# A change to a kernel

A Trainium2 kernel in Tile. Each change is traced through the code before it is run; then its result is given, and at the end why.

## The inputs

From the reference program:

~~~python
D_MODEL = 1024
BATCH = 1
SEQ = 512
DEPTH = 2
GRID_W = 64
CTX_LEN = 256
N_EVEN = (DEPTH + 1) // 2
N_ODD = DEPTH // 2
MLA_HEADS = 8
MLA_Q_RANK = 384
MLA_KV_RANK = 256
MLA_NOPE = 64
MLA_ROPE = 32
MLA_V = 64
MLA_QK = MLA_NOPE + MLA_ROPE
GQA_HEADS = 8
GQA_KV_HEADS = 2
GQA_DIM = 64
EVEN_SPLITS = (MLA_Q_RANK, MLA_KV_RANK, MLA_ROPE, GQA_HEADS * GQA_DIM,
               GQA_KV_HEADS * GQA_DIM, GQA_KV_HEADS * GQA_DIM)
EVEN_IN = sum(EVEN_SPLITS)
EVEN_MIX = MLA_HEADS * MLA_V + GQA_HEADS * GQA_DIM
MLSTM_HEADS = 8
MLSTM_QK = 64
MLSTM_V = 128
MLSTM_CONV = 3
MLSTM_CHUNK = 64
ODD_SPLITS = (2 * MLSTM_HEADS * MLSTM_QK, MLSTM_HEADS * MLSTM_V, MLSTM_HEADS * MLSTM_V, 4 * MLSTM_HEADS)
ODD_IN = sum(ODD_SPLITS)
D_FF = 2816
FFN_CONV = 3
Q_BLOCK = 128
ROPE_THETA = 10000.0
EPS = 1e-6
CHUNK = 64
N_A_LAYERS = DEPTH // 2
N_B_LAYERS = DEPTH - N_A_LAYERS
D_RNN = D_MODEL
N_LRU_BLOCKS = 8
LRU_BLOCK = D_RNN // N_LRU_BLOCKS
CONV_WIDTH = 4
LRU_C = 8.0
N_HEADS = 8
def setup_inputs(seed=0):
    out = dict(first_inputs(seed))
    for name, value in second_inputs(seed + 1).items():
        if name != "x":
            out[name + "_2"] = value
    return out
def setup_inputs(seed=0):
    import zlib
    import numpy as np
    out = dict(_drawn_inputs(seed))
    spreads = {}
    factors = {'norm1_g': 3.262,
     'ffn_conv_b': 7.068,
     'mla_qa_g': 8.0,
     'mla_kva_g': 7.062,
     'mla_q_g': 8.0,
     'mla_k_g': 8.0,
     'gqa_q_g': 8.0,
     'gqa_k_g': 8.0,
     'ml_conv_b': 7.579,
     'ml_out_g': 2.991,
     'ffn1_norm_2': 4.966,
     'ffn2_norm_2': 5.804,
     'mix_norm_2': 3.497,
     'rec_b_a_2': 8.0,
     'rec_b_x_2': 8.0,
     'kv_norm_2': 4.44,
     'k_norm_2': 8.0,
     'q_norm_2': 8.0,
     'lambda_q1_2': 6.787,
     'lambda_q2_2': 12.041,
     'sub_norm_2': 131.707}
    for name, (base, spread) in spreads.items():
        noise = np.random.default_rng([zlib.crc32(name.encode()), seed]).standard_normal(out[name].shape)
        drawn = base * np.exp(spread * noise) if base else spread * noise
        out[name] = __import__('jax').numpy.asarray(drawn.astype(out[name].dtype))
    for name, factor in factors.items():
        out[name] = (out[name] * factor).astype(out[name].dtype)
    return out
~~~

## The kernel

This version passes the check below. Parts that the changes do not touch are left out, as marked.

~~~python
import math
from contextlib import ExitStack
import numpy as np
import concourse.bacc as _bacc
import concourse.bass as bass
import concourse.tile as tile
from concourse import mybir
from concourse.bass_utils import run_bass_kernel_spmd
from concourse.masks import make_identity
F32 = mybir.dt.float32
F32R = mybir.dt.float32r
AF = mybir.ActivationFunctionType
# ... lines 13 to 16 left out
P = 128
D = 1024
NK = 8
T = 512
TC = 256
TT = T + TC
DFF = 2816
NFF = 22
EPS = 1e-6
NF = DFF // P
GROUPS = ((0, 6), (6, 6), (12, 5), (17, 5))
# ... lines 28 to 36 left out
def colblock(w, c0, n=P):
    return w[:, c0:c0 + n].rearrange("(k p) n -> p k n", p=P)
class Stream:
    def __init__(self, nc, pool, nst, nhl):
        self.nc, self.pool, self.nst, self.nhl = nc, pool, nst, nhl
        self.req, self.i, self.nd, self.ns = [], 0, 0, 0
        self.st, self.hl = {}, {}
    def add(self, key, ap, raw=False):
        self.req.append((key, ap, raw))
# ... lines 46 to 48 left out
        t = self.pool.tile([P, 1024], F32, tag="ws", bufs=self.nst, name=f"ws{j}")
# ... lines 50 to 58 left out
        h = self.pool.tile([P, 1024], F32R, tag="wh", bufs=self.nhl, name=f"wh{j}")
        l = self.pool.tile([P, 1024], F32R, tag="wl", bufs=self.nhl, name=f"wl{j}")
        self.nc.scalar.activation(h[:, :n], t[:, :n], AF.Copy)
        self.nc.vector.tensor_tensor(l[:, :n], t[:, :n], h[:, :n], ALU.subtract)
        self.hl[j] = tuple(z[:, :n].rearrange("p (a b) -> p a b", b=b) for z in (h, l))
# ... lines 64 to 80 left out
    def get(self, key, held=0):
        i = self.i
        assert self.req[i][0] == key, (self.req[i][0], key)
        self.i += 1
        self.advance(i, held)
        return self.hl.pop(i)
class Kernel:
    def __init__(self, tc, I, es):
        self.tc, self.nc, self.I, self.es = tc, tc.nc, I, es
        nc = self.nc
        self.cp = es.enter_context(tc.tile_pool(name="cp", bufs=1))
        self.wp = es.enter_context(tc.tile_pool(name="wp", bufs=1))
# ... lines 93 to 99 left out
        self.ws = Stream(nc, self.wp, 3, 4)
        self.ada_plan, self.ada_run = [], []
    def nm(self, s="t"):
        self.uid += 1
        return f"{s}_{self.uid}"
    def pool(self, name, side=None):
        s = ExitStack()
        p = s.enter_context(self.tc.tile_pool(name=name, bufs=1, side=side))
        return s, p
    def psum(self, **bufs):
        if self.psx is not None:
            self.psx.close()
        self.psx = ExitStack()
        self.ps = self.psx.enter_context(self.tc.tile_pool(name=self.nm("ps"), bufs=1, space=PSUM))
        self.pbufs = bufs or dict(E=1, M=2)
    def bank(self, tag):
        p, n = (self.ps2, 2) if tag == "D" else (self.ps, self.pbufs[tag])
        return p.tile([P, 2, 512] if tag in "DET" else [P, 512], F32, tag=tag, bufs=n, name=self.nm(tag))
    def dbl(self):
        self.nd += 1
        return self.bank("E" if "E" in self.pbufs and self.nd % 3 == 0 else "D")
    def mps(self):
        return self.bank("M")
    def tmp(self, n, dt=F32, tag=None, bufs=2):
        return self.tp.tile([P, n], dt, tag=tag or f"t{n}", bufs=bufs, name=self.nm("t"))
    def consts(self):
# ... lines 126 to 128 left out
        self.ones = cp.tile([P, P], F32, name="ones")
# ... lines 130 to 132 left out
    def vectors(self):
# ... lines 134 to 139 left out
        for name, n in VECS:
# ... lines 141 to 146 left out
            done = 0
# ... lines 148 to 171 left out
    def v(self, name, i, n=1):
        o = self.vo[name] + i
        return self.VC[:, o:o + n]
    def mm3(self, out, w, k, x, sl, start, stop, nk):
        nc = self.nc
        wh, wl = w
        xh, xl = x
# ... lines 179 to 181 left out
    def split(self, hi, lo, src, eng="v", scale=None):
        nc = self.nc
        if scale is None:
            nc.scalar.activation(hi, src, AF.Copy)
            (nc.vector if eng == "v" else nc.gpsimd).tensor_tensor(lo, src, hi, ALU.subtract)
        else:
            nc.scalar.activation(hi, src, AF.Copy, scale=scale)
            nc.vector.scalar_tensor_tensor(lo, src, scale, hi.bitcast(F32), ALU.mult, ALU.subtract)
    def fm(self, outs, w, x, nk=NK, k0=0, kw=0, first=True, last=True):
        nc = self.nc
        wh, wl = w
        xh, xl = x
        for k in range(nk):
            a = first and k == 0
            z = last and k == nk - 1
            for o, s in outs:
                nc.tensor.matmul(o, wh[:, kw + k], xh[:, k0 + k, s], start=a, stop=False)
            for o, s in outs:
# ... lines 200 to 209 stand in the diff
            nc.scalar.activation(acc, x, AF.Square)
            return
        t = self.tmp(T, tag="sq")
        nt = x.shape[-1]
        nc.scalar.activation(t[:, :nt], x, AF.Square)
        (nc.vector if last else nc.gpsimd).tensor_tensor(acc, acc, t[:, :nt], ALU.add)
    def rcols(self, acc, nt, eps=EPS, dim=D):
        nc = self.nc
        q = self.mps()
        for t in range(nt):
            nc.tensor.matmul(q[:, 2 * t:2 * t + 2], acc[:, t * P:(t + 1) * P], self.ones[:, :2],
                             start=True, stop=True)
        m = self.tmp(8, tag="rc")
        nc.vector.tensor_scalar(m[:, :nt], q[:, :2 * nt].rearrange("p (t u) -> p t u", u=2)[:, :, 0],
                                1.0 / dim, eps, ALU.mult, ALU.add)
        r = self.tmp(8, tag="rr", bufs=4)
        nc.gpsimd.tensor_tensor(r[:, :nt], m[:, :nt], self.mhalf[:, :nt], ALU.pow)
        return r
    def diag(self, r, nt):
        d = self.tmp(TT, tag="diag", bufs=1)
        dv = d[:, :nt * P].rearrange("p (t q) -> p t q", q=P)
        self.nc.vector.tensor_tensor(dv, self.ident.unsqueeze(1).to_broadcast([P, nt, P]),
                                     r[:, :nt].unsqueeze(2).to_broadcast([P, nt, P]), ALU.mult)
        return d
    def rbcast(self, d, nt, out):
# ... lines 235 to 237 left out
    def acts512(self):
        p = self.p512
        return (p.tile([P, NK, T], F32R, tag="ah", bufs=2, name=self.nm("ah")),
                p.tile([P, NK, T], F32R, tag="al", bufs=2, name=self.nm("al")))
    class Deferred:
        pass
    def deferred(self, gname, g0, eps=EPS):
# ... lines 245 to 247 left out
        d.eps = eps
        d.acc = self.p512.tile([P, T], F32, tag="acc", bufs=1, name=self.nm("acc"))
        d.rB = None
        return d
    def feed(self, d, n, stats=True):
        g = self.v(d.g[0], d.g[1] + n)
        self.split(d.x[0][:, n], d.x[1][:, n], self.xT[:, n], scale=g)
        if stats:
            self.sq_acc(d.acc, self.xT[:, n], n, n == NK - 1)
# ... lines 257 to 262 left out
    def stat2(self, d):
        d.rB = self.p512.tile([P, T], F32, tag="rB", bufs=1, name=self.nm("rB"))
        self.rbcast(d.dg, 4, d.rB)
    def plan_swiglu(self, key, wg, wu, wd):
        for gi, (m0, nm) in enumerate(GROUPS):
# ... lines 268 to 273 left out
    def plan_down(self, key, gi, wd):
        m0, nm = GROUPS[gi]
        for n in range(NK):
            self.ws.add((key, "d", gi, n), colblock(wd[m0 * P:(m0 + nm) * P], n * P))
    def down512(self, key, gi, hs, scale, on_x=None):
        nc = self.nc
        m0, nm = GROUPS[gi]
        for n in range(NK):
            wh, wl = self.ws.get((key, "d", gi, n))
            q = self.mps()
            for k in range(nm):
                hh, hl = hs[m0 + k]
# ... lines 286 to 296 left out
                self.hp.tile([P, w], F32R, tag="hl", bufs=n, name=self.nm("hl")))
    def swiglu(self, key, d, on_x):
        nc = self.nc
        hs = {}
        sl = slice(0, T)
        for gi, (m0, nm) in enumerate(GROUPS):
# ... lines 303 to 322 left out
    def nat(self, key, nreq, x, tiles, outs, off=0, hooks={}, ada=0):
        nc = self.nc
        xh, xl = x
        for j in range(nreq):
            if j in hooks:
                hooks[j]()
            wh, wl = self.ws.get((key, j))
# ... lines 330 to 339 left out
    def plan_nat(self, key, w, c0, n, kc, hooks={}, ada=0):
        nk = w.shape[0] // P
# ... lines 342 to 346 left out
    def rec_consts(self):
# ... lines 348 to 350 left out
        y, w, s, s2, acc, e = t
# ... lines 352 to 370 left out
        I, ws = self.I, self.ws
# ... lines 372 to 385 left out
    def plan_wout(self, key, w):
        for j in range(4):
            self.ws.add((key, 0, j), w[j * 256:(j + 1) * 256, 0:512].rearrange("(k p) n -> p k n", p=P))
        for n in range(4, NK):
            self.ws.add((key, n), colblock(w, n * P))
    def wout_k(self, key, x, k):
        nc = self.nc
        if k == 0:
            self.wo = [d[:, i] for d in (self.bank("D"), self.bank("D")) for i in range(2)]
        if k % 2 == 0:
            self.ww = self.ws.get((key, 0, k // 2))
        wh, wl = (w[:, k % 2] for w in self.ww)
        xh, xl = x
        for n in range(4):
            s = slice(n * P, (n + 1) * P)
# ... lines 401 to 413 stand in the diff
        sl = slice(0, T)
        R = rp.tile([P, NK, T], F32, name="R")
        X = rp.tile([P, NK, T], F32, name="X")
        def gates(m):
            w = (self.ws.get(("ra", m)), self.ws.get(("rx", m), 1))
            q = self.dbl()
            for i in range(2):
                self.fm([(q[:, i], sl)], w[i], self.rx_hl[m % 2], nk=1)
            nc.scalar.activation(R[:, m], q[:, 0], AF.Sigmoid, bias=self.v("rec_b_a_2", m))
            g = self.tmp(T, tag="tb")
            nc.scalar.activation(g, q[:, 1], AF.Sigmoid, bias=self.v("rec_b_x_2", m))
            nc.gpsimd.tensor_tensor(X[:, m], X[:, m], g, ALU.mult)
        xh = [rp.tile([P, 1, T], F32R, name=f"rxh{i}") for i in range(2)]
        xl = [rp.tile([P, 1, T], F32R, name=f"rxl{i}") for i in range(2)]
        self.rx_hl = list(zip(xh, xl))
        for m in range(NK):
# ... lines 430 to 441 left out
            cw = [self.v("rec_conv_w_2", 8 * j + m) for j in range(4)]
# ... lines 443 to 449 left out
        A = p5.tile([P, NK, T], F32, tag="al", bufs=2, name="A")
# ... lines 451 to 468 left out
        hl = self.acts512()
# ... lines 470 to 478 left out
        def evac(n, q):
            nc.vector.tensor_tensor(self.xT[:, n], q, self.xT[:, n], ALU.add)
            on_x(n)
# ... lines 482 to 485 left out
    def bcast(self, ap, n, name, pool=None):
        t = (pool or self.cp).tile([P, n], F32, name=name)
        self.nc.gpsimd.dma_start(t, ap.partition_broadcast(P))
        return t
    def rope_loads(self, pool, cname, sname, n, nt, name):
        C = pool.tile([P, nt, n], F32, name=name + "C")
# ... lines 492 to 495 left out
    def rope_gain(self, tabs, gain, blocks):
        nc = self.nc
        C, S = tabs
        nt, n = C.shape[1], C.shape[2]
# ... lines 500 to 509 left out
    def rope(self, out, src, C, S, blocks, tag, out2=None):
# ... lines 511 to 522 left out
    def headms(self, src, h, n, ss, tag="sq", bufs=2):
# ... lines 524 to 533 left out
        I = self.I
# ... lines 535 to 541 left out
    def kv(self, d):
        nc, I = self.nc, self.I
        es, kp = self.pool("kp", "right")
# ... lines 545 to 547 left out
        C, S = self.rope_tables(kp, "rope2_c", "rope2_s", gk, 64, 4, 1, "kr2")
# ... lines 549 to 574 left out
        nc, cp, I = self.nc, self.cp, self.I
# ... lines 576 to 593 left out
        I = self.I
# ... lines 595 to 597 left out
    def diff(self, d, on_x):
        nc, I = self.nc, self.I
        p5 = self.p512
        es, ap = self.pool("ap", "right")
        Q = p5.tile([P, 8, 4, P], F32, tag="al", bufs=2, name="dfQ")
# ... lines 603 to 620 left out
        C, S = self.rope_tables(ap, "rope2_c", "rope2_s", gq, 64, 4, 1, "qr2")
        r2 = ap.tile([P, 4], F32, name="r2")
        r8 = ap.tile([P, 4], F32, name="r8")
        late = [None]
# ... lines 625 to 646 left out
        hl = self.acts512()
        units = [(h, i) for h in range(8) for i in range(4)]
        U = [dict(W=(i + 1) * P) for h, i in units]
# ... lines 650 to 700 left out
        def piece(h, p, b):
            if p == 0:
                q = st[h]["q"] = ap.tile([P, 2, T], F32R, tag="qs", bufs=2, name=self.nm("qs"))
            for t in range(4):
                src = Q[:, h, t] if p == 0 else kn[h][:, t, p - 1].rearrange("p u e -> p (u e)")
# ... lines 706 to 729 left out
            nc.vector.tensor_reduce(ss[:, :4], st[h].pop("sq"), AX.X, ALU.add)
# ... lines 731 to 745 left out
        def first(p):
# ... lines 747 to 749 left out
        for h in range(2):
# ... lines 751 to 757 left out
            for t in range(4):
                q = Q[:, h * 4:h * 4 + 4, t]
                src = o[t].rearrange("p (h n) -> p h n", n=P)
# ... lines 761 to 769 left out
        late[0] = None
        load(2)
        self.psum(A=1, B=2, V=1)
# ... lines 773 to 786 left out
        def evac(n, q):
            nc.vector.tensor_tensor(self.xT[:, n], q, self.xT[:, n], ALU.add)
            on_x(n)
# ... lines 790 to 792 left out
    def ada_consts(self):
# ... lines 794 to 801 left out
        self.A = [cp.tile([P, 48, 2], F32, name=f"ada{i}") for i in range(2)]
# ... lines 803 to 809 left out
    def plan_ada(self, n):
        for i in range(min(n, len(self.ada_plan))):
            layer, piece, h, j = self.ada_plan.pop(0)
# ... lines 813 to 816 left out
    def ada(self, n, flush=True):
        nc = self.nc
        for i in range(n):
            if not self.ada_run or self.ws.req[self.ws.i][0] != ("ada",) + self.ada_run[0]:
                return
            layer, piece, h, j = self.ada_run.pop(0)
# ... lines 823 to 838 left out
    def ada_flush(self):
        nc = self.nc
        for layer, piece, h, row in self.pending:
# ... lines 842 to 844 left out
            i = piece * 8 + h * 4
            b = self.v("ada_b", layer * 48 + i, 4)
            nc.vector.tensor_tensor(self.A[layer][:, i:i + 4], q[:, 0:8].rearrange("p (j u) -> p j u", u=2),
                                    b.unsqueeze(2).to_broadcast([P, 4, 2]), ALU.add)
        self.pending = []
    def mod(self, layer, piece, n, who):
        i = piece * 8 + n
        return self.A[layer][:, i, who:who + 1]
    def scale_cols(self, layer, piece, gname, name):
        t = self.cp.tile([P, 8, 2], F32, name=name)
        g = self.v(gname, layer * 8, 8).unsqueeze(2).to_broadcast([P, 8, 2])
# ... lines 856 to 875 stand in the diff
        wu, wd = I["ffn_w_up"][layer], I["ffn_w_down"][layer]
        for gi, (m0, nm) in enumerate(GROUPS):
            for m in range(m0, m0 + nm):
                for i, kk in enumerate(("cg", "cu")):
                    self.ws.add((kk, layer, m), colblock(wu, i * DFF + m * P))
                    if 0 < m < NF - 1:
                        self.plan_ada(1)
                if m == m0 and gi:
                    self.plan_down(("cf", layer), gi - 1, wd)
        self.plan_down(("cf", layer), 3, wd)
    def conv3(self, out, src, w, b, n):
        nc = self.nc
# ... lines 888 to 894 stand in the diff
        W = TT if ctx else T
        key = ("cf", layer)
        for gi, (m0, nm) in enumerate(GROUPS):
            for m in range(m0, m0 + nm):
                q = self.dbl()
                if ctx:
                    c = [self.mps() for i in range(1 if m else 2)]
                    c = [c[i % len(c)][:, i * TC:(i + 1) * TC] for i in range(2)]
                jobs = []
                for i, kk in enumerate(("cg", "cu")):
# ... lines 905 to 917 stand in the diff
                self.conv3(a[:, lat], q[:, 0], cw, cb, T)
                if ctx:
                    self.conv3(a[:, cs], c[0], cw, cb, TC)
                nc.scalar.activation(a[:, :W], a[:, :W], AF.Silu)
                nc.vector.tensor_tensor(a[:, lat], a[:, lat], q[:, 1], ALU.mult)
                if ctx:
                    nc.vector.tensor_tensor(a[:, cs], a[:, cs], c[1], ALU.mult)
# ... lines 925 to 951 stand in the diff
    def plan_start(self):
        self.ada_jobs((0, 1, 0), (0, 0, 0), (0, 1, 1), (0, 0, 1), (0, 2), (0, 4), (0, 3))
        self.plan_ada(8)
    def start(self, x, raw, pool):
# ... lines 956 to 959 left out
        def sq(t):
            h = raw[:, t].rearrange("p (u n) -> p u n", u=2)
            s0, s1 = self.tmp(T, tag="sq"), self.tmp(T, tag="ta")
            nc.scalar.activation(s0, h[:, 0], AF.Square, accum_out=ss[:, t, 0:1])
# ... lines 964 to 981 left out
    def start_half(self, x, raw, h):
# ... lines 983 to 988 left out
        ts = {}
# ... lines 990 to 996 left out
        def parts(i):
            self.split(x[0][:, 4 * h + i], x[1][:, 4 * h + i], ts.pop(i))
        self.pipeline(4, ((0, affine), (1, parts)))
    def plan_attn(self):
        I = self.I
# ... lines 1002 to 1018 left out
    def pipeline(n, stages, tail=None):
        for u in range(n + max(l for l, _ in stages)):
            for lag, f in stages:
                if 0 <= u - lag < n:
                    f(u - lag)
            if tail is not None and u >= n:
                tail(u - n)
# ... lines 1026 to 1037 left out
    def attn(self):
        nc, I = self.nc, self.I
# ... lines 1040 to 1042 left out
        esO, pO = self.pool("attO", "right")
# ... lines 1044 to 1052 left out
        M = pM.tile([P, 6, 384], F32, name="rawM")
        es7, p7 = self.pool("p7", "left")
        x = (p7.tile([P, NK, TT], F32R, name="x7h"), p7.tile([P, NK, TT], F32R, name="x7l"))
# ... lines 1056 to 1129 left out
        esg, pg = self.pool("attg", "left")
# ... lines 1131 to 1156 left out
                qs = pg.tile([P, 2, TT], F32R, tag="qs", bufs=2, name=self.nm("qs"))
# ... lines 1158 to 1201 left out
        def run(prep, scores, value, sc, c0):
# ... lines 1203 to 1205 left out
            U = [dict(W=768 if t < 4 else 256) for h, t in units]
# ... lines 1207 to 1286 left out
        Q = pN.tile([P, 6, 8, 96], F32, name="mq")
# ... lines 1288 to 1290 left out
        late = None
        for t in range(6):
# ... lines 1293 to 1295 left out
            for k in range(3):
                wh, wl = w[k][0][:, 0], w[k][1][:, 0]
# ... lines 1298 to 1309 left out
            late = lambda t=t, r8=r8: nc.vector.tensor_scalar(scM[:, t], r8, 96.0 ** -0.5, None, ALU.mult)
# ... lines 1311 to 1319 left out
        late = None
        for t in range(6):
            b = self.dbl()
            s = slice(t * P, (t + 1) * P)
            for k in range(2):
                wh, wl = w[k][0][:, 0], w[k][1][:, 0]
                for i in range(2):
                    cs = slice(i * 512, (i + 1) * 512)
# ... lines 1328 to 1333 left out
            sq = self.tmp(512, tag="sq")
            nc.scalar.activation(sq[:, 0:32], kr, AF.Square, accum_out=sr[:, 0:1])
            sq = self.tmp(512, tag="sq")
# ... lines 1337 to 1347 left out
            else:
                nc.vector.tensor_tensor(kp, krv, g_mk[:, 64:96].unsqueeze(1), ALU.mult)
            if late is not None:
                late()
            def late(t=t, r8=r8, kp=kp, bv=bv):
                nc.vector.tensor_tensor(K[:, t, :, 0:64], bv[:, :, 0], r8.unsqueeze(2).to_broadcast([P, 8, 64]),
                                        ALU.mult)
                nc.gpsimd.tensor_tensor(K[:, t, :, 64:96], kp.to_broadcast([P, 8, 32]),
                                        r8.unsqueeze(2).to_broadcast([P, 8, 32]), ALU.mult)
        late()
        esL.close()
        esm, pm = self.pool("attm", "right")
        run(prep_m, scores_m, lambda h, j: V[:, j, h], scM, 0)
        esm.close()
# ... lines 1362 to 1368 stand in the diff
        xh = ph.tile([P, NK, TT], F32R, name="aoxh")
        xl = ph.tile([P, NK, TT], F32R, name="aoxl")
        for t in range(6):
            b = self.dbl().rearrange("p a b -> p (a b)")
            for n in range(NK):
                nc.tensor.transpose(b[:, n * P:(n + 1) * P], self.O[:, t, n * P:(n + 1) * P], self.ident)
            o = slice(t * P, (t + 1) * P)
# ... lines 1376 to 1391 stand in the diff
        for t in range(6):
            w = self.ws.get(("x1", t))[:, 0]
            q = self.dbl().rearrange("p a b -> p (a b)")
            for n in range(NK):
                nc.tensor.transpose(q[:, n * P:(n + 1) * P], w[:, n * P:(n + 1) * P], self.ident)
            o = self.xT[:, :, t * P:(t + 1) * P] if t < 4 else self.cT[:, :, (t - 4) * P:(t - 3) * P]
            qv = q.rearrange("p (n s) -> p n s", s=P)
            if t % 2:
                nc.vector.tensor_copy(o, qv)
            else:
                nc.scalar.activation(o, qv, AF.Copy)
    def plan_mlstm(self, ada=()):
# ... lines 1404 to 1412 stand in the diff
            ws.add(("mo", c), colblock(w, 2048 + c * P))
        self.plan_wout("mw", I["ml_w_out"][0])
    def ml_gates(self, x, pg):
        nc, I = self.nc, self.I
        R = 40
        st = []
        w = self.ws.get(("mg",))
        for i in range(2):
            g = pg.tile([P, 8, 104], F32R, name=f"mgw{i}")
            nc.scalar.activation(g, self.ones.unsqueeze(1)[:, :, 0:104].to_broadcast([P, 8, 104]), AF.Copy, scale=0.0)
            for r, c in ((0, 8), (32, 24), (64, 0), (96, 16)):
                nc.scalar.activation(g[:, :, r:r + 8], w[i][:, :, c:c + 8].bitcast(F32), AF.Copy)
            st.append(g)
        q = self.dbl()
        self.fm([(q[0:104, 0], slice(0, T)), (q[0:104, 1, :TC], slice(T, TT))], st, x)
        bias = pg.tile([P, 2], F32, name="mgb")
# ... lines 1429 to 1439 left out
        nc.scalar.activation(e, e, AF.Ln, bias=1.0)
# ... lines 1441 to 1449 left out
        tot, m0 = pg.tile([R, 1], F32, name="mgt"), pg.tile([R, 1], F32, name="mgm0")
# ... lines 1451 to 1457 left out
        R4 = pg.tile([P, T], F32, name="mgR4")
# ... lines 1459 to 1463 left out
        nc.gpsimd.dma_start(self.Ud[0, :, 0:TC], U[0:8, T:])
        nc.gpsimd.dma_start(self.Ud[0, :, TC:], U[0:8, 0:T])
        nc.gpsimd.dma_start(self.Ud[1, :, 0:T], U[32:40, 0:T])
        nc.gpsimd.dma_start(self.Ud[1, :, T:], U[32:40, T:])
        return R4
    def ml_cols(self, R4, pool):
        nc = self.nc
        b = self.mps()
        for t in range(4):
            nc.tensor.transpose(b[:, t * P:(t + 1) * P], R4[:, t * P:(t + 1) * P], self.ident)
        bv = b.rearrange("p (t r) -> p t r", r=P)
        self.nM = pool.tile([P, 4, 40], F32, name="mlnM")
# ... lines 1476 to 1482 stand in the diff
        self.qd = self.dp.tile([4, P, T], F32, name="mqd")
        self.kd = self.dp.tile([4, P, TT], F32, name="mkd")
# ... lines 1485 to 1513 stand in the diff
            for t in range(6):
                v = pi.tile([P, 512], F32, tag="mvn", bufs=2, name=self.nm("mvn"))
                if t % 2:
                    nc.vector.tensor_copy(v, o[t])
                else:
# ... lines 1519 to 1526 stand in the diff
        units = [(h, j) for h in range(8) for j in range(4)]
        U = [dict(c=TC + P * j, Wf=TC + P * (j + 1), Wb=P * (4 - j) + TC) for h, j in units]
        def til(shape, tag, bufs, dt=F32, pool=None):
            return (pool or mp).tile(shape, dt, tag=tag, bufs=bufs, name=self.nm(tag))
        def load(h):
# ... lines 1532 to 1535 left out
            s["kf"] = self.tmp(TT, tag="ca", bufs=3)
# ... lines 1537 to 1588 left out
        def M(u):
# ... lines 1590 to 1609 left out
        def Tr(u):
# ... lines 1611 to 1613 left out
            for t in range(6):
                src = f[:, t * P:(t + 1) * P] if t <= j + 2 else b[:, (t - j - 2) * P:(t - j - 1) * P]
# ... lines 1616 to 1651 left out
        def at(k, f, dh=0):
# ... lines 1653 to 1657 left out
        for c in range(8):
            q = self.dbl()[:, 0]
            w = self.ws.get(("mo", c))
            if c in ahead:
                ahead[c]()
            if c == 7:
                dms = [self.ws.spare(t) for t in ("wh", "wl")]
                masks(0)
            self.fm([(q, slice(0, T))], w, x)
            v = self.tmp(T, tag="tb")
            nc.scalar.activation(v, q, AF.Sigmoid)
            nc.gpsimd.dma_start(self.od[c], v)
# ... lines 1670 to 1677 stand in the diff
        self.pipeline(len(units), ((3, CpA), (4, Ev), (-2, decay), (0, at(0, keysH, 1)), (0, at(1, queriesH, 1)),
                                   (10, last(n6h)), (5, last(n2)), (0, M), (0, at(1, keysL, 1)),
                                   (0, at(2, queriesL, 1)), (8, last(n3)), (12, last(n6l)), (1, R),
# ... lines 1681 to 1694 stand in the diff
        def plan_sw(key, f, layer):
            self.plan_swiglu(key, I[f % "gate"][layer], I[f % "up"][layer], I[f % "down"][layer])
        self.plan_start()
        self.plan_attn()
        self.plan_cffn(0, ada=((0, 5), (1, 1), (1, 0), (1, 2), (1, 4)))
# ... lines 1700 to 1709 left out
        esO = self.attn()
        def openx():
            self.px = es.enter_context(tc.tile_pool(name="px", bufs=1))
            self.xT = self.px.tile([P, NK, T], F32, name="xT")
# ... lines 1714 to 1741 stand in the diff
        ffn(lambda: self.swiglu("a", d, lambda n: self.feed(d2, n)))
        d3 = self.deferred("ffn2_norm_2", 0)
        self.rec(d2, lambda n: self.feed(d3, n))
        d4 = self.deferred("kv_norm_2", 0)
        d5 = self.deferred("ffn1_norm_2", 8)
        d5.acc = d4.acc
        def both(n):
            self.feed(d4, n)
            self.feed(d5, n, False)
        ffn(lambda: self.swiglu("b", d3, both))
# ... lines 1752 to 1754 left out
        ffn(lambda: self.swiglu("c", d5, lambda n: self.feed(d6, n)))
        d7 = self.deferred("ffn2_norm_2", 8)
        self.diff(d6, lambda n: self.feed(d7, n))
        ffn(lambda: self.swiglu("d", d7, None))
        for t in range(4):
            for h in range(2):
                q = self.mps()
                for n in range(4):
                    nc.tensor.transpose(q[:, n * P:(n + 1) * P], self.xT[:, h * 4 + n, t * P:(t + 1) * P], self.ident)
                o = self.tmp(T, tag="ta" if h else "tb")
                if h:
                    nc.vector.tensor_copy(o, q)
# ... lines 1767 to 1810 stand in the diff
    a = ang.astype(np.float64)
    return np.cos(a).astype(np.float32), (np.sin(a) * sg).astype(np.float32)
def axial(n_tokens, rot):
    rows = n_tokens // 64
# ... lines 1815 to 1819 left out
    return cos_sin(np.concatenate([ar, ar, ac, ac], axis=-1), np.concatenate([-np.ones(nf), np.ones(nf)] * 2))
def const_inputs():
    ang = np.arange(T, dtype=np.float32)[:, None] * inv_freq(np.arange(0, 64, 2), 64)[None, :]
    c2, s2 = cos_sin(np.concatenate([ang, ang], axis=-1), np.concatenate([-np.ones(32), np.ones(32)]))
# ... lines 1824 to 1852 left out
~~~

## The check

Each version is built for the chip and then run in the instruction-level simulator with its race detector on. The run must end, and the outputs must be finite and agree with the reference within bounds. A version can fail by a data race, a semaphore race, a deadlock, NaN or inf, wrong values, a read of memory that it has not written, or a refusal by the build. The simulator fills memory that was never written with NaN and refuses most reads of bytes that still belong to an earlier tile. Tile gives a tile its slot at its first write; tiles of one tag take their slots in the order in which the code first writes them, while other ready work may be reordered; a deadlock over slots is found when the kernel is built.

## Change 1, to the kernel above

~~~diff
--- before.py
+++ after.py
@@ -200,10 +200,13 @@
                 nc.tensor.matmul(o, wh[:, kw + k], xl[:, k0 + k, s], start=False, stop=False)
             for o, s in outs:
                 nc.tensor.matmul(o, wl[:, kw + k], xh[:, k0 + k, s], start=False, stop=z)
-    def fm_side(self, jobs, x, nk=NK):
-        for k in range(nk):
-            for outs, w in jobs:
-                self.fm(outs, w, x, 1, k, k, k == 0, k == nk - 1)
+    def fm_side(self, jobs, x, hook):
+        for p in range(len(jobs[0][0])):
+            for k in range(NK):
+                if p == 0 and k == NK // 2:
+                    hook()
+                for outs, w in jobs:
+                    self.fm(outs[p:p + 1], w, x, 1, k, k, k == 0, k == NK - 1)
     def sq_acc(self, acc, x, n, last):
         nc = self.nc
         if n == 0:
@@ -401,13 +404,16 @@
             nc.tensor.matmul(self.wo[n], wh[:, s], xh[:, k], start=k == 0, stop=False)
             nc.tensor.matmul(self.wo[n], wh[:, s], xl[:, k], start=False, stop=False)
             nc.tensor.matmul(self.wo[n], wl[:, s], xh[:, k], start=False, stop=k == NK - 1)
-    def wout_end(self, key, x, evac):
+    def wout_end(self, key, x, evac, last_two=None):
         for n in range(4):
             evac(n, self.wo[n])
-        for n in range(4, NK):
+        for n in range(4, NK - 2 if last_two else NK):
             q = self.mps()
             self.fm([(q, slice(0, T))], self.ws.get((key, n)), x)
             evac(n, q)
+        if last_two:
+            w = [self.ws.get((key, n), n - NK + 2) for n in (NK - 2, NK - 1)]
+            last_two(lambda i, s, q: self.fm([(q, s)], w[i], x))
     def rec(self, d, on_x):
         nc, tc = self.nc, self.tc
         es, rp = self.pool("rp", "right")
@@ -856,20 +862,42 @@
         self.nc.vector.scalar_tensor_tensor(t, self.A[layer][:, piece * 8:piece * 8 + 8], 1.0, g, ALU.add, ALU.mult)
         return t
     def parts(self, ctx):
-        r = [(0, slice(0, T), self.xT)]
+        r = [(0, slice(0, T), lambda n: self.xT[:, n])]
         if ctx:
-            r.append((1, slice(T, TT), self.cT))
+            r.append((1, slice(T, TT), lambda n: self.cT[:, n]))
         return r
-    def mod_sq(self, acc, n, ctx):
-        nc = self.nc
-        for who, s, x in self.parts(ctx):
-            if n == 0:
-                nc.scalar.activation(acc[:, s], x[:, n], AF.Square)
-            else:
-                w = s.stop - s.start
-                t = self.tmp(T, tag="sq")
-                nc.scalar.activation(t[:, :w], x[:, n], AF.Square)
-                (nc.vector if n == NK - 1 else nc.gpsimd).tensor_tensor(acc[:, s], acc[:, s], t[:, :w], ALU.add)
+    def halves(self, ctx):
+        if ctx:
+            return self.parts(True)
+        return [(0, s, lambda n, s=s: self.xT[:, n, s]) for s in (slice(0, TC), slice(TC, T))]
+    def add_to(self, part, n, q, layer, piece):
+        who, s, x = part
+        self.nc.vector.scalar_tensor_tensor(x(n), q, self.mod(layer, piece, n, who), x(n), ALU.mult, ALU.add)
+    def mod_sq(self, part, n):
+        nc = self.nc
+        who, s, x = part
+        acc = self.acc[:, s]
+        if n == 0:
+            nc.scalar.activation(acc, x(n), AF.Square)
+            return
+        w = s.stop - s.start
+        t = self.tmp(T, tag="sq")
+        nc.scalar.activation(t[:, :w], x(n), AF.Square)
+        (nc.vector if n == NK - 1 else nc.gpsimd).tensor_tensor(acc, acc, t[:, :w], ALU.add)
+    def last_two(self, ctx, mm, add, mid, on_x):
+        qs = []
+        for p, part in enumerate(self.halves(ctx)):
+            w = part[1].stop - part[1].start
+            for i in range(2):
+                q = (self.mps() if p else self.bank("D")[:, 0])[:, :w]
+                mm(i, part[1], q)
+                qs.append((part, NK - 2 + i, q))
+            if p:
+                mid()
+            for part, n, q in qs:
+                add(part, n, q)
+                on_x(part, n)
+            qs = []
     def plan_cffn(self, layer, ada=()):
         self.ada_jobs(*ada)
         I = self.I
@@ -888,7 +916,7 @@
         nc.scalar.activation(out, src, AF.Identity, bias=b, scale=w[1])
         nc.vector.scalar_tensor_tensor(out[:, 1:n], src[:, 0:n - 1], w[0], out[:, 1:n], ALU.mult, ALU.add)
         nc.vector.scalar_tensor_tensor(out[:, 0:n - 1], src[:, 1:n], w[2], out[:, 0:n - 1], ALU.mult, ALU.add)
-    def cffn(self, layer, x, ctx, on_x):
+    def cffn(self, layer, x, ctx, on_x, z, mid):
         nc = self.nc
         hs = {}
         lat, cs = slice(0, T), slice(T, TT)
@@ -905,13 +933,15 @@
                     outs = [(q[:, i], lat)]
                     if ctx:
                         outs.append((c[i], cs))
+                    elif m == 0:
+                        outs = [(q[:, i, h[1]], h[1]) for h in self.halves(False)]
                     jobs.append((outs, self.ws.get((kk, layer, m), i if m == 0 else 0)))
                     if m:
                         self.fm(*jobs[-1], x)
                         if m < NF - 1:
                             self.ada(1, False)
                 if m == 0:
-                    self.fm_side(jobs, x)
+                    self.fm_side(jobs, x, z.late)
                 a = self.tmp(TT, tag="ca", bufs=3)
                 cw = [self.v("ffn_conv_w", layer * 66 + j * 22 + m) for j in range(3)]
                 cb = self.v("ffn_conv_b", layer * 22 + m)
@@ -925,27 +955,34 @@
                 hs[m] = self.htiles(W)
                 self.split(hs[m][0], hs[m][1], a[:, :W], eng="p")
                 if m == m0 and gi:
-                    self.cdown(layer, gi - 1, hs, ctx, on_x)
-        self.cdown(layer, 3, hs, ctx, on_x)
-    def cdown(self, layer, gi, hs, ctx, on_x):
+                    self.cdown(layer, gi - 1, hs, ctx, on_x, mid)
+        self.cdown(layer, 3, hs, ctx, on_x, mid)
+    def cdown(self, layer, gi, hs, ctx, on_x, mid):
         nc = self.nc
         self.ada_flush()
         m0, nm = GROUPS[gi]
-        for n in range(NK):
-            wh, wl = self.ws.get((("cf", layer), "d", gi, n))
+        key = ("cf", layer)
+        def mm(w, outs):
+            for k in range(nm):
+                for i, (u, h) in enumerate(((0, 0), (0, 1), (1, 0))):
+                    for o, s in outs:
+                        nc.tensor.matmul(o, w[u][:, k], hs[m0 + k][h][:, s], start=k == 0 and i == 0,
+                                         stop=k == nm - 1 and i == 2)
+        split = gi == 3 and mid is not None
+        parts = self.parts(ctx)
+        for n in range(NK - 2 if split else NK):
+            w = self.ws.get((key, "d", gi, n))
             q = self.dbl()
-            outs = [(q[:, 0], slice(0, T))]
-            if ctx:
-                outs.append((q[:, 1, :TC], slice(T, TT)))
-            for k in range(nm):
-                for i, (w, h) in enumerate(((wh, 0), (wh, 1), (wl, 0))):
-                    for o, s in outs:
-                        nc.tensor.matmul(o, w[:, k], hs[m0 + k][h][:, s], start=k == 0 and i == 0,
-                                         stop=k == nm - 1 and i == 2)
-            for (who, s, xt), (o, _) in zip(self.parts(ctx), outs):
-                nc.vector.scalar_tensor_tensor(xt[:, n], o, self.mod(layer, 5, n, who), xt[:, n], ALU.mult, ALU.add)
-            if gi == 3:
-                on_x(n)
+            outs = [(q[:, i, :s.stop - s.start], s) for i, (who, s, x) in enumerate(parts)]
+            mm(w, outs)
+            for p, (o, _) in zip(parts, outs):
+                self.add_to(p, n, o, layer, 5)
+                if gi == 3:
+                    on_x(p, n)
+        if split:
+            w = [self.ws.get((key, "d", gi, n), n - NK + 2) for n in (NK - 2, NK - 1)]
+            self.last_two(ctx, lambda i, s, q: mm(w[i], [(q, s)]), lambda p, n, q: self.add_to(p, n, q, layer, 5),
+                          mid, on_x)
     def x_tile(self, t):
         I = self.I
         return I["x"][0, t * P:(t + 1) * P, :] if t < 4 else I["ctx"][0, (t - 4) * P:(t - 3) * P, :]
@@ -1362,7 +1399,7 @@
         esN.close()
         self.O = O
         return esO, esC
-    def attn_out(self, esO, openx, px):
+    def attn_out(self, esO, openx, mid, done):
         nc = self.nc
         openx()
         eh, ph = self.pool("aoh", "left")
@@ -1376,16 +1413,21 @@
             self.split(xh[:, :, o], xl[:, :, o], b.rearrange("p (n q) -> p n q", q=P))
         for e in esO:
             e.close()
-        for n in range(NK):
-            wh, wl = self.ws.get(("ao", n))
-            q = self.dbl() if n else self.bank("D")
+        parts = self.parts(True)
+        for n in range(NK - 2):
+            w = self.ws.get(("ao", n))
+            q = self.bank("D")
             outs = ((q[:, 0], slice(0, T)), (q[:, 1, :TC], slice(T, TT)))
-            self.fm(outs, (wh, wl), (xh, xl))
+            self.fm(outs, w, (xh, xl))
             if n == 0:
                 self.load_x1()
-            for (who, s, xt), (o, _) in zip(self.parts(True), outs):
-                nc.vector.scalar_tensor_tensor(xt[:, n], o, self.mod(0, 2, n, who), xt[:, n], ALU.mult, ALU.add)
-            px(n)
+            for p, (o, _) in zip(parts, outs):
+                self.add_to(p, n, o, 0, 2)
+                self.mod_sq(p, n)
+        w = [self.ws.get(("ao", n), n - NK + 2) for n in (NK - 2, NK - 1)]
+        self.last_two(True, lambda i, s, q: self.fm([(q, s)], w[i], (xh, xl)),
+                      lambda p, n, q: self.add_to(p, n, q, 0, 2), mid, self.mod_sq)
+        done()
         eh.close()
     def load_x1(self):
         nc = self.nc
@@ -1404,9 +1446,10 @@
         I, ws = self.I, self.ws
         self.ada_jobs(*((1, p) for p in ada))
         w = I["ml_w_in"][0]
-        ws.add(("mg",), colblock(w, 3072, 32))
         for c in (4, 5, 6, 7, 0, 1, 2, 3):
             ws.add(("mqk", c), colblock(w, c * P))
+            if c == 5:
+                ws.add(("mg",), colblock(w, 3072, 32))
         for h in range(2):
             self.plan_nat(("mv", h), w, 1024 + h * 512, 512, 2, ada=2)
         for c in range(8):
@@ -1476,7 +1519,7 @@
         self.em = pool.tile([P, 4, 40], F32, name="mlem")
         nc.vector.tensor_scalar(self.nM, bv[:, :, 0:40], -1.0, None, ALU.mult)
         nc.scalar.activation(self.em, bv[:, :, 64:104], AF.Exp, scale=-1.0)
-    def ml_in(self, x, es7, on_x):
+    def ml_in(self, x, es7, z, openx):
         nc, I = self.nc, self.I
         es, pi = self.pool("mli", "right")
         esg, pg = self.pool("mlg", "right")
@@ -1485,29 +1528,37 @@
         self.vd = self.dp.tile([TT, D], F32, name="mvd")
         self.od = self.dp.tile([8, P, T], F32, name="mod")
         lat, cs = slice(0, T), slice(T, TT)
-        R4 = self.ml_gates(x, pg)
-        for c in (4, 5, 6, 7, 0, 1, 2, 3):
-            isk = c >= 4
+        conv_w = lambda c: [self.v("ml_conv_w", j * 8 + c) for j in range(3)]
+        def job(c, held=0):
             q = self.dbl()
-            outs = [(q[:, 0], lat)] + ([(q[:, 1, :TC], cs)] if isk else [])
-            self.fm(outs, self.ws.get(("mqk", c)), x)
+            outs = [(q[:, 0], lat)] + ([(q[:, 1, :TC], cs)] if c >= 4 else [])
+            return outs, self.ws.get(("mqk", c), held)
+        def post(c, outs):
             a = pg.tile([P, TT], F32, tag="mca", bufs=2, name=self.nm("mca"))
-            cw = [self.v("ml_conv_w", j * 8 + c) for j in range(3)]
-            cb = self.v("ml_conv_b", c)
-            self.conv3(a[:, lat], q[:, 0], cw, cb, T)
-            W = T
-            if isk:
-                self.conv3(a[:, cs], q[:, 1, :TC], cw, cb, TC)
-                W = TT
+            W = TT if len(outs) == 2 else T
+            for o, s in outs:
+                self.conv3(a[:, s], o, conv_w(c), self.v("ml_conv_b", c), s.stop - s.start)
             nc.scalar.activation(a[:, :W], a[:, :W], AF.Silu)
-            if isk:
+            if c >= 4:
                 nc.gpsimd.dma_start(self.kd[c - 4, :, TC:], a[:, lat])
                 nc.gpsimd.dma_start(self.kd[c - 4, :, 0:TC], a[:, cs])
             else:
                 nc.gpsimd.dma_start(self.qd[c], a[:, :W])
-            if c == 5:
+        first = [job(4), job(5, 1)]
+        self.fm_side(first, x, z.late)
+        self.esc.close()
+        self.acc = self.px.tile([P, T], F32, name="accm")
+        for c in (4, 5):
+            post(c, first[c - 4][0])
+        R4 = self.ml_gates(x, pg)
+        for c in (6, 7, 0, 1, 2, 3):
+            outs, w = job(c)
+            self.fm(outs, w, x)
+            post(c, outs)
+            if c == 2:
                 self.ml_cols(R4, self.px)
         esg.close()
+        self.psum()
         for h in range(2):
             o = self.six()
             self.nat(("mv", h), 4, x, range(6), o, ada=2)
@@ -1519,8 +1570,8 @@
                     nc.scalar.activation(v, o[t], AF.Copy)
                 r = (t + 2) % 6 * P
                 nc.gpsimd.dma_start(self.vd[r:r + P, h * 512:(h + 1) * 512], v)
-        self.ml_heads(x, es, pi, es7, on_x)
-    def ml_heads(self, x, esi, pi, es7, on_x):
+        return self.ml_heads(x, es, pi, es7, openx)
+    def ml_heads(self, x, esi, pi, es7, openx):
         nc = self.nc
         esp, pp = self.pool("mlp", "left")
         st = [dict() for h in range(8)]
@@ -1670,8 +1721,9 @@
         esi.close()
         es7.close()
         self.psum(T=1, V=1, B=1)
+        eso, po = self.pool("mlo", "right")
+        hl = (po.tile([P, NK, T], F32R, name="mhlh"), po.tile([P, NK, T], F32R, name="mhll"))
         es, mp = self.pool("mlh", "right")
-        hl = (mp.tile([P, NK, T], F32R, name="mhlh"), mp.tile([P, NK, T], F32R, name="mhll"))
         decay(0)
         decay(1)
         S_(0)
@@ -1681,14 +1733,21 @@
                                    (0, at(1, masks, 1)), (9, last(n4)), (-1, S_), (2, Tr), (3, PV), (9, last(n5)),
                                    (0, at(2, load, 2)), (3, at(3, load_v, 2)), (4, last(load_o))),
                       lambda i: self.wout_k("mw", hl, min(i, 6)) if i < 6 or i == 8 else None)
-        self.psum()
-        def evac(n, q):
-            nc.vector.scalar_tensor_tensor(self.xT[:, n], q, self.mod(1, 2, n, 0), self.xT[:, n], ALU.mult, ALU.add)
-            on_x(n)
-        self.wout_k("mw", hl, NK - 1)
-        self.wout_end("mw", hl, evac)
         es.close()
         esp.close()
+        self.psum(M=2, A=2)
+        part = self.parts(False)[0]
+        def evac(n, q):
+            self.add_to(part, n, q, 1, 2)
+            self.mod_sq(part, n)
+        self.wout_k("mw", hl, NK - 1)
+        z = self.mod_norm(1, 4, 3, "norm2_g", False)
+        self.wout_end("mw", hl, evac, lambda mm: self.last_two(False, mm, lambda p, n, q: self.add_to(p, n, q, 1, 2),
+                                                               lambda: z.stats(0), self.mod_sq))
+        x5 = openx()
+        z.run(x5)
+        eso.close()
+        return x5, z
     def main(self, out):
         nc, tc, es, I = self.nc, self.tc, self.es, self.I
         f1, f2 = "ffn1_w_%s_2", "ffn2_w_%s_2"
@@ -1714,28 +1773,30 @@
             self.esc, pc = self.pool("pc", "left")
             self.cT = pc.tile([P, NK, TC], F32, name="cT")
             self.acc = pc.tile([P, TT], F32, name="accm")
-        self.attn_out(esO, openx, lambda n: self.mod_sq(self.acc, n, True))
-        es7, p7 = self.pool("p7b", "right")
-        x7 = (p7.tile([P, NK, TT], F32R, name="x7h"), p7.tile([P, NK, TT], F32R, name="x7l"))
+        z = self.mod_norm(0, 4, 3, "norm2_g", True)
+        x7 = []
+        def done():
+            es7, p7 = self.pool("p7b", "right")
+            x7[:] = p7.tile([P, NK, TT], F32R, name="x7h"), p7.tile([P, NK, TT], F32R, name="x7l"), es7
+            z.run(x7)
+        self.psum(M=2, A=2)
+        self.attn_out(esO, openx, lambda: z.stats(0), done)
         esh, self.hp = self.pool("hp0", "right")
-        self.mod_norm(x7, 0, 4, 3, "norm2_g", True)
-        self.psum(M=2, A=2)
-        self.cffn(0, x7, True, lambda n: self.mod_sq(self.acc, n, True))
-        self.psum()
+        z1 = self.mod_norm(1, 1, 0, "norm1_g", True)
+        self.cffn(0, x7[:2], True, self.mod_sq, z, lambda: z1.stats(0))
         esh.close()
-        self.mod_norm(x7, 1, 1, 0, "norm1_g", True)
-        self.esc.close()
-        self.acc = self.px.tile([P, T], F32, name="accm")
-        self.ml_in(x7, es7, lambda n: self.mod_sq(self.acc, n, False))
-        self.p512 = es.enter_context(tc.tile_pool(name="p512", bufs=1))
+        z1.run(x7)
+        def open5():
+            self.p512 = es.enter_context(tc.tile_pool(name="p512", bufs=1))
+            return self.acts512()
+        x5, z = self.ml_in(x7[:2], x7[2], z1, open5)
         def ffn(f):
             eh, self.hp = self.pool(self.nm("hp"), "right")
             f()
             eh.close()
-        x5 = self.acts512()
-        self.mod_norm(x5, 1, 4, 3, "norm2_g", False)
         d = self.deferred("ffn1_norm_2", 0)
-        ffn(lambda: self.cffn(1, x5, False, lambda n: self.feed(d, n)))
+        ffn(lambda: self.cffn(1, x5, False, lambda p, n: self.feed(d, n), z, None))
+        self.psum()
         self.rec_consts()
         self.lam_consts()
         d2 = self.deferred("mix_norm_2", 0)
@@ -1767,44 +1828,63 @@
                 else:
                     nc.scalar.activation(o, q, AF.Copy)
                 nc.sync.dma_start(out[0, t * P:(t + 1) * P, h * T:(h + 1) * T], o)
-    def mod_norm(self, x, layer, psc, psh, gname, ctx):
-        nc = self.nc
-        nt = 6 if ctx else 4
-        parts = self.parts(ctx)
-        W = nt * P
-        r = self.rcols(self.acc, nt)
-        a = self.scale_cols(layer, psc, gname, f"a{layer}{psc}")
-        d = self.tmp(TT, tag="diag", bufs=1)
-        q = self.dbl()
-        rB = q.rearrange("p a b -> p (a b)")
-        for t0, t1 in ((0, 4), (4, nt))[:len(parts)]:
-            s, n = slice(t0 * P, t1 * P), t1 - t0
-            nc.vector.tensor_tensor(d[:, s].rearrange("p (t q) -> p t q", q=P),
+    def mod_norm(self, layer, psc, psh, gname, ctx):
+        z = Kernel.Deferred()
+        nc = self.nc
+        halves = self.halves(ctx)
+        z.r, z.d, ts = {}, {}, {}
+        def stats(i):
+            s = halves[i][1]
+            if i == 0:
+                z.a = self.scale_cols(layer, psc, gname, f"a{layer}{psc}")
+            z.r[i] = self.rcols(self.acc[:, s], (s.stop - s.start) // P)
+        def diags(i):
+            s = halves[i][1]
+            n = (s.stop - s.start) // P
+            if i == 0:
+                z.full = self.tmp(TT, tag="diag", bufs=1)
+            nc.vector.tensor_tensor(z.full[:, s].rearrange("p (t q) -> p t q", q=P),
                                     self.ident.unsqueeze(1).to_broadcast([P, n, P]),
-                                    r[:, t0:t1].unsqueeze(2).to_broadcast([P, n, P]), ALU.mult)
-            nc.tensor.matmul(rB[:, s], self.ones, d[:, s], start=True, stop=True)
-        on_pool = (1, 3, 5)
-        ts = {}
-        def scaled(n):
-            ts[n] = t = self.tmp(TT, tag="ca", bufs=3)
-            for who, s, src in parts:
-                nc.vector.scalar_tensor_tensor(t[:, s], src[:, n], a[:, n, who:who + 1], rB[:, s], ALU.mult, ALU.mult)
-        def high(n):
-            t, hi = ts[n], x[0][:, n, :W]
-            for who, s, _ in parts:
-                nc.scalar.activation(t[:, s] if n in on_pool else hi[:, s], t[:, s], AF.Identity,
-                                     bias=self.mod(layer, psh, n, who))
-            if n in on_pool:
-                nc.scalar.activation(hi, t[:, :W], AF.Copy)
-        def low(n):
-            t, hi, lo = ts.pop(n), x[0][:, n, :W], x[1][:, n, :W]
-            if n in on_pool:
-                nc.gpsimd.tensor_tensor(lo, t[:, :W], hi, ALU.subtract)
-                return
-            for who, s, _ in parts:
-                nc.vector.scalar_tensor_tensor(lo[:, s], t[:, s], self.mod(layer, psh, n, who), hi[:, s].bitcast(F32),
-                                               ALU.add, ALU.subtract)
-        self.pipeline(NK, ((0, scaled), (0, high), (1, low)))
+                                    z.r[i][:, :n].unsqueeze(2).to_broadcast([P, n, P]), ALU.mult)
+        def bcast(i):
+            s = halves[i][1]
+            z.d[i] = q = self.bank("A")[:, :s.stop - s.start]
+            nc.tensor.matmul(q, self.ones, z.full[:, s], start=True, stop=True)
+        def chunks(i, x, ns):
+            who, s, src = halves[i]
+            w = s.stop - s.start
+            on_pool = (1, 3, 5)
+            def scaled(n):
+                ts[n] = t = self.tmp(TT, tag="ca", bufs=3)[:, :w]
+                nc.vector.scalar_tensor_tensor(t, src(n), z.a[:, n, who:who + 1], z.d[i], ALU.mult, ALU.mult)
+            def high(n):
+                t, hi, sh = ts[n], x[0][:, n, s], self.mod(layer, psh, n, who)
+                if n in on_pool:
+                    nc.scalar.activation(t, t, AF.Identity, bias=sh)
+                    nc.scalar.activation(hi, t, AF.Copy)
+                else:
+                    nc.scalar.activation(hi, t, AF.Identity, bias=sh)
+            def low(n):
+                t, hi, lo = ts.pop(n), x[0][:, n, s], x[1][:, n, s]
+                if n in on_pool:
+                    nc.gpsimd.tensor_tensor(lo, t, hi, ALU.subtract)
+                else:
+                    nc.vector.scalar_tensor_tensor(lo, t, self.mod(layer, psh, n, who), hi.bitcast(F32),
+                                                   ALU.add, ALU.subtract)
+            self.pipeline(len(ns), tuple((l, lambda u, f=f: f(ns[u])) for l, f in ((0, scaled), (0, high), (1, low))))
+        def run(x):
+            z.x = x
+            diags(0)
+            bcast(0)
+            stats(1)
+            chunks(0, x, (0, 1, 2, 3))
+            diags(1)
+            chunks(0, x, (4, 5, 6, 7))
+        def late():
+            bcast(1)
+            chunks(1, z.x, tuple(range(NK)))
+        z.stats, z.run, z.late = stats, run, late
+        return z
 def inv_freq(k, n):
     return (10000.0 ** (-k.astype(np.float64) / n)).astype(np.float32)
 def cos_sin(ang, sg):
~~~

### Trace

1. Diff in order.
- `fm_side`: loops part p, then k, and calls `hook()` at p=0, k=4.
- `wout_end`: n=6,7 may go to `last_two`, with two weight pairs held.
- `parts` returns lambdas. New `halves`, `add_to`, `mod_sq(part, n)`, `last_two` (2 D tiles, 2 M tiles, `mid()`).
- `cffn`: m=0 outputs split by halves, `z.late` as hook. `cdown`: split for gi=3 when `mid` is set.
- `attn_out`: n=6,7 through `last_two`, then `done()` before `eh.close()`.
- `plan_mlstm`/`ml_in`: "mg" moves behind c=5; c=4,5 run as a pair; `esc.close()` and the new `acc` come after the pair.
- `ml_heads`: `hl` in its own pool "mlo", `psum(M=2, A=2)`, returns `x5, z`.
- `main`: order of pools and `psum` calls. `mod_norm`: split into stats, run, late; tags A, M, diag, ca, rr.

2. PSUM banks. D has 2 bufs of 2 banks in `ps2`, so 4 banks; `psum(M=2, A=2)` adds 4, which makes 8. `dbl()` takes E only if "E" is in `pbufs`, so D is used throughout these phases. `self.psum()` is called again before `six()` and `nat`, and after `cffn(1)`. The total fits.

3. `last_two`, `ctx=True`. At p=0, D tiles for n=6,7 are filled over slice 0:512, added, squared; `qs = []`. At p=1, two M tiles of width 256 are filled, then `mid()` runs `stats(0)`, whose `rcols` asks for a third M tile. Question: with M bufs=2, does this matmul wait for a release that waits for it? The first M tile is released after `add(part, n, q)`, which comes later in the code. That add needs only the finished matmuls, `x(n)` and the modulation column; neither it nor the following `mod_sq` reads anything of `stats(0)`. `mod_sq` at p=1 writes `acc[:, 512:768]`, while `stats(0)` reads `acc[:, 0:512]`. The add is therefore ready work on another engine and may be placed first; the third M tile then gets its slot. The tag order (M6, M7, stats tile) is unchanged by that. No cycle follows.

4. Is `acc[:, lat]` complete at `stats(0)`? The p=0 adds and `mod_sq` for n=6,7 stand before the p=1 pass, and n=0..5 before them. `stats(1)` is called inside `run`, after `last_two` returned. For `ctx=False` the slices are 0:256 and 256:512. For n<6 `mod_sq` gets the full part, which covers both halves. Each range is written by n=0 through Square first.

5. `fm_side` with halves in one bank, `cffn(1)`, m=0. Outputs are `q[:, i, 0:256]` and `q[:, i, 256:512]`, both in one bank for each i. At p=0 the k loop runs 0..7 for both i; only then does p=1 issue `start=True`. The Trainium skill's PSUM page says that such a start clears bits over the whole bank and leaves the data. Group p=0 has stopped, so its sums stay, and no later matmul adds to it. i=0 and i=1 lie in different banks of the D tile. For `ctx=True` at m=0, c comes from two M tiles, again separate banks.

6. The hook. `z.late` does `bcast(1)` and writes `x[0][:, n, s1]`, `x[1][:, n, s1]` for n=0..7. The p=0 matmuls read only `s0`; the p=1 matmuls stand after the hook, so every read of `s1` follows its write in code order and Tile adds the waits. The `s0` half is written by `run` in two chunk groups, 0..3 and 4..7. `bcast(1)` reads `z.full[:, s1]`, which `diags(1)` wrote in `run`. The "diag" tag has one buffer; no other request for it stands between `run` and `late` in the three uses.

7. Bank A holds `z.d[0]` and `z.d[1]`, two slots. ada jobs in `cffn` start at m=1, after the hook at m=0. For z1, `run` comes after the last cdown. The tail of `ada` is left out; either way its A or M tiles come after or before these in code, and nothing read by `late` waits for the ada jobs that stand after it.

8. Modulation columns. `z1.stats(0)` needs A[1] piece 1; `cdown(0, 3)` begins with `ada_flush`, and the jobs were spread over m=1..20 (40 requests for five pieces). Layer 0, pieces 4 and 3, were formerly needed directly after `attn_out`, in which no ada stands, so they are flushed before it. For `ml_heads`, (1,3) comes from `nat(..., ada=2)`, which runs earlier, and (1,4) is one of the five pieces spread over `cffn(0)`.

9. Stream order. `plan_mlstm` adds 4, 5, mg, 6, 7, 0..3; the code gets 4, 5, mg in `ml_gates`, then 6, 7, 0, 1, 2, 3. They agree. Held counts: `n - NK + 2` gives 0 and 1; `job(5, 1)` gives 1; four wh slots suffice.

10. Pool lifetimes. `mod_norm(0, ...)` is called before `openx`, when `self.cT` does not exist yet; the lambdas read it only at use, and `self.acc` is read in `stats`. `p7b` (right) opens in `done` while aoh (left) is open. `esc.close()` comes after `z.late`, the last reader of cT; no other left pool is open above pc. mlo lies under mlh on the right; `es.close()` then `eso.close()` is in order. mlp is closed before p512 opens.

11. Space. aoh 48 KiB + p7b 48 KiB + pc 11 KiB = 107 KiB. `rec` already has p512 at 68 KiB (ah and al twice 16 KiB each, acc, rB) plus rp at 40 KiB or more, so 108 KiB beside the same px, wp, tp, cp. The new peak stays under one that fits. mlo 32 + p512 68 = 100 KiB is smaller.

12. Operands. `scaled` and `add_to` each have one PSUM tensor input; GpSimd gets only SBUF tiles; A tiles are [P, 512], width at most 512. `chunks` uses "ca" tiles cut to w, popped by `low` one stage later, with three buffers. `x7[:]` holds three items; `x7[:2]` and `x7[2]` match `ml_in`. The comprehension name `x` in cdown stays local.

13. Weighing. The riskiest new access is the third M tile in `mid()`; it is closed by the adds at p=1 not depending on `stats(0)`. The late half of x is closed by code order in `fm_side`. Nothing found fails; the forecast is that the version passes, with the remaining doubt on the slot order and on the unseen parts of ada.

Verdict before the run: it passes the check (chance of passing: 80 in 100).

### Result

The version deadlocked.

~~~text
DeadlockException: Deadlock detected!
Tile ws80_6089 (needed by I-6090, InstDMACopy from kernel.py::51) is waiting for a slot of tag 'ws' of pool 'wp' (bufs=3); all of that tag's slots are held by ws77_5828, ws78_5891, ws79_5897.
Tile M_1160_6009 (needed by I-6010, InstMatmult from kernel.py::223) is waiting for a slot of tag 'M' of pool 'ps_1125' (bufs=2); all of that tag's slots are held by M_1158_5957, M_1159_5982.
If the tiles on a line above must be live at the same time, raise bufs= for their tag or give some of them another tag.
  line 1929, in kernel: with tile.TileContext(nc) as tc:
~~~

## Trying a fix

`M_1160_6009` is the statistics tile of `rcols`, needed by its first matmul I-6010; its tag `M` has 2 slots, held by `M_1158_5957` and `M_1159_5982`. In `last_two` at `p` = 1, `self.mps()` takes both for n = 6 and 7, and `mid()` then asks for a third before the adds that would free them. On VectorE `rcols` puts its `tensor_scalar`, which needs I-6010, in front of those adds; they were evidently not moved ahead, contrary to step 3. The line for `ws80_6089`, with `ws77_5828`, `ws78_5891` and `ws79_5897`, is likely the weight stream stalled behind this. The change set it off with `mid()` before the adds. One repair is to leave `M` a slot there. All 8 banks are taken, but both `A` slots are idle, so the second part can use them and `mid()` keeps its place.

~~~diff
--- before.py
+++ after.py
@@ -890,5 +890,5 @@
             w = part[1].stop - part[1].start
             for i in range(2):
-                q = (self.mps() if p else self.bank("D")[:, 0])[:, :w]
+                q = (self.bank("A") if p else self.bank("D")[:, 0])[:, :w]
                 mm(i, part[1], q)
                 qs.append((part, NK - 2 + i, q))
~~~

The statistics matmul then finds an `M` slot, since earlier `M` tiles are read out before it in code order. Each printed use of `last_two` runs under `psum(M=2, A=2)`, and its two `A` tiles are released by the adds before `bcast(0)` asks for one. Width is 256 in a 512-column bank and the count stays at 8 banks. The remaining risk is an ordering fault later in the build that the deadlock hid; that weighs less than the fault closed. Chance of passing: 77 in 100.

The patched version passed the check.

The run confirms that moving the second part's two tiles from `M` to `A` ends the deadlock and that it hid no second fault that the check finds; the patched version was not run on a chip. It cures the fault for the check and keeps `mid()` ahead of the adds. What it gives up is the idle `A` pair: `bcast(0)` now needs a slot that an add frees. Calling `mid()` after the adds would be another place.

## Why change 1 failed

The deciding rule comes from the code and the message: three live tiles were wanted from a tag with two slots, and the reads that free a slot stood behind a reader of the third on the same engine. That those adds stay behind it remains an inference from the stall. Before the change `rcols` followed every add, so its request never stood between the writes and the reads of two `M` tiles.

On a chip. The build stops while the instructions are being ordered, so no program exists and nothing reaches a chip.

The trace in hindsight. Step 3 reached the right place and closed it wrongly: "The add is therefore ready work on another engine and may be placed first". The permission to reorder was taken as a promise. The step did not list what `stats(0)` itself puts on the adds' engine. Writing the Vector queue in code order beside the slot count would have shown the loop. Step 13 repeats the closure, "closed by the adds at p=1 not depending on `stats(0)`". Data independence alone did not free the slot.

Counting the names drawn since the pool `ps_1125` was opened places the reported stall in `attn_out`. The same `mid()` pattern stands in `cdown` for layer 0 and in `wout_end`, and the patched line in `last_two` serves all three. Step 2's bank total of 8 is right but says nothing of how many `M` tiles are live at once. The counts in steps 8 and 11 hold up on recounting.

To carry over. When a change inserts a tile request between the writes and the reads of tiles of the same tag, count the live tiles against `bufs`. If they exceed it, do not rely on later readers being moved ahead of inserted work on their own engine.
